# A change to a kernel

A Trainium2 kernel in Tile for eight cores. Each change is traced through the code before it is run; then its result is given, and at the end why.

## The inputs

From the reference program:

~~~python
D_MODEL = 1024
BATCH = 1
SEQ = 256
DEPTH = 2
GRID_W = 64
CTX_LEN = 256
N_BRANCH = 4
BRANCH_WIDTH = 256
POOL_WIDTH = 256
POOL_GROUPS = 4
POOL_GROUP_DIM = POOL_WIDTH // POOL_GROUPS
POOL_WINDOWS = (2, 4, 8, 16)
NA_HEADS = 4
NA_HEAD_DIM = 64
NA_WIDTH = NA_HEADS * NA_HEAD_DIM
NA_ROWS = 8
NA_COLS = 16
DIFF_HEADS = 4
DIFF_HEAD_DIM = 32
DIFF_QK_WIDTH = DIFF_HEADS * 2 * DIFF_HEAD_DIM
DIFF_V_WIDTH = DIFF_HEADS * 2 * DIFF_HEAD_DIM
MLA_HEADS = 4
MLA_NOPE_DIM = 64
MLA_ROPE_DIM = 32
MLA_V_DIM = 64
MLA_Q_RANK = 256
MLA_KV_RANK = 128
FFN_HIDDEN = 2816
N_ADA = 9
ROPE_BASE = 10000.0
Q_BLOCK = 128
NORM_EPS = 1e-6
NEG_INF = -1e30
MIX_SPLITS = (POOL_WIDTH, NA_WIDTH, NA_WIDTH, NA_WIDTH, DIFF_QK_WIDTH, DIFF_QK_WIDTH, DIFF_V_WIDTH, MLA_Q_RANK, MLA_KV_RANK, MLA_ROPE_DIM, N_BRANCH * D_MODEL)
MIX_IN_WIDTH = sum(MIX_SPLITS)
kernel_name = 'hybrid_pool_na_diff_mla_dit_block'
~~~

The reference program's inputs, by name, type and shape, before any split over the cores:

~~~text
x: bfloat16 [1, 256, 1024]
c: bfloat16 [1, 1024]
ctx: bfloat16 [1, 256, 1024]
c_ctx: bfloat16 [1024]
ada_w: bfloat16 [2, 1024, 9216]
ada_b: bfloat16 [2, 9216]
norm_g: bfloat16 [2, 3, 1024]
ffn_w_in: bfloat16 [2, 2, 1024, 5632]
ffn_w_out: bfloat16 [2, 2, 2816, 1024]
mix_w_in: bfloat16 [2, 1024, 6304]
pool_w: bfloat16 [2, 4, 64, 64]
pool_scale: bfloat16 [2, 256]
na_rpb: bfloat16 [2, 4, 15, 31]
diff_lambda: bfloat16 [2, 4, 32]
diff_subln_g: bfloat16 [2, 64]
mla_q_norm_g: bfloat16 [2, 256]
mla_kv_norm_g: bfloat16 [2, 128]
mla_w_qb: bfloat16 [2, 256, 384]
mla_w_kvb: bfloat16 [2, 128, 512]
branch_w_out: bfloat16 [2, 4, 256, 1024]
mix_w_out: bfloat16 [2, 1024, 1024]
final_norm_g: bfloat16 [1024]
~~~

## The kernel

This version passes the check below. Parts that the changes do not touch are left out, as marked.

~~~python
import math
import numpy as np
import ml_dtypes
import concourse.bass as bass
from concourse import mybir
BF = mybir.dt.bfloat16
F16 = mybir.dt.float16
F32 = mybir.dt.float32
I32 = mybir.dt.int32
ACT = mybir.ActivationFunctionType
ALU = mybir.AluOpType
AX = mybir.AxisListType
# ... lines 13 to 15 left out
LAT, CTX, HA, HB = 0, 1, 2, 3
# ... lines 17 to 31 left out
def _constants():
# ... lines 33 to 53 left out
    mask = np.full((64, 64), -1e30)
    for j in range(64):
        s = min(max(j - 8, 0), 48)
        mask[63 - j, s:s + 16] = 0.0
    mask = np.tile(mask[:, None, :], (2, 4, 1)).reshape(128, 256)
# ... lines 59 to 67 left out
    return _bf(np.stack([ident, flip, perm], 1)), rope.astype(np.float16), _bf(mask), band.astype(np.float16)
def kernel(tc, ins, outs):
# ... lines 70 to 76 left out
    k_band = nc.inline_tensor(np.ascontiguousarray(c_band), name="k_band")
    pid = nc.partition_id()
    half = pid // 4
    from contextlib import ExitStack
    with ExitStack() as st:
        wp = st.enter_context(tc.sbuf_pool(name="wp", bufs=1))
        ap_ = st.enter_context(tc.sbuf_pool(name="actp", bufs=1))
        pp = st.enter_context(tc.psum_pool(name="pp", bufs=8))
        dp = st.enter_context(tc.tile_pool(name="dp", bufs=1, space=bass.MemoryType.DRAM))
        def ps(shape, dt=F32):
            return pp.tile(shape, dt, tag="ps", name="ps")
        SYNC = mybir.DependencyInfo(mybir.DependencyClass.Sync, mybir.DependencyReason.DATA)
        chain = []
        paced, pacing = [], [False]
        def wload(dst, src, depth=2):
            i = nc.sync.dma_start(out=dst, in_=src)
            if len(chain) >= depth:
                tc.add_manual_dep(i.ins, chain[-depth].ins.name, SYNC, reason="few bulk loads in flight")
            chain.append(i)
            if pacing[0]:
                paced.append(i)
        def pump(k):
            for _ in range(min(k, len(paced))):
                tc.add_manual_dep(paced.pop(0).ins, pe_last[0].ins.name, SYNC, reason="load between exchanges")
        pe_last = [None]
        ET = mybir.EngineType
        st.enter_context(tc.manual_schedule(engines={ET.PE, ET.DVE, ET.Activation}))
        vecA = wp.tile([128, 128], BF, name="vecA")
        vecB = wp.tile([128, 128], BF, name="vecB")
        vecC = wp.tile([32, 128], BF, name="vecC")
        warm = wp.tile([128, 1], F32, name="warm")
        nc.vector.memset(warm[:], 0.0)
        nc.gpsimd.memset(vecC[:], 0.0)
        mats = wp.tile([128, 3, 128], BF, name="mats")
        ident, flip, perm = mats[:, 0, :], mats[:, 1, :], mats[:, 2, :]
        xin = wp.tile([32, 2, 1024], BF, name="xin")
        rows = lambda v: v.rearrange("(k p) -> k p", p=128)
        nc.sync.dma_start(out=vecA[0:8, :], in_=rows(ins["c"][0, :]))
        nc.scalar.dma_start(out=mats[:], in_=k_mats[:, :, :])
        nc.sync.dma_start(out=vecA[8:16, :], in_=rows(ins["c_ctx"][:]))
        nc.scalar.dma_start(out=vecA[16:88, :], in_=rows(ins["ada_b"][0, :]))
        def ada_src(l, lo, n):
            return ins["ada_w"][l, :, :].rearrange("(k p) n -> p k n", p=128)[:, :, bass.ds(pid * n + lo, n)]
        nc.scalar.dma_start(out=xin[:, 0, :], in_=ins["x"][0, :, :])
        nc.scalar.activation(out=warm[:], in_=warm[:], func=ACT.Tanh)
        adawA = wp.tile([128, 8, 256], BF, name="adawA")
        wload(adawA[:], ada_src(0, 0, 256))
        nc.scalar.dma_start(out=xin[:, 1, :], in_=ins["ctx"][0, :, :])
        nc.sync.dma_start(out=vecB[0:48, :], in_=ins["norm_g"][:, :, :].rearrange("l s (k p) -> (l s k) p", p=128))
        def load_ffn(l, f, between=None):
            wi = wp.tile([128, 8, 2, 352], BF, name=f"wi{l}{f}", tag="wi", bufs=2)
            src = ins["ffn_w_in"][l, f, :, :].rearrange("(k p) n -> p k n", p=128)
            for ab in range(2):
                for k2 in range(2):
                    wload(wi[:, 4 * k2:4 * k2 + 4, ab, :], src[:, 4 * k2:4 * k2 + 4, bass.ds(pid * 352 + ab * 2816, 352)])
            if between:
                between()
            wo = wp.tile([128, 3, 1024], BF, name=f"wo{l}{f}", tag="wo", bufs=2)
            so = ins["ffn_w_out"][l, f, :, :]
            wload(wo[:, 0:2, :], so[0:256, :].rearrange("(k p) n -> p k n", p=128))
            wload(wo[0:96, 2, :], so[256:352, :])
            return wi, wo
        def load_mix(l, between=None):
            w = ins["mix_w_in"][l, :, :].rearrange("(k p) n -> p k n", p=128)
            hd = pid % 4
            A = wp.tile([128, 8, 128], BF, name=f"wA{l}", tag="wA")
            wload(A[:, :, 0:64], w[:, :, bass.ds(hd * 64, 64)], 4)
            wload(A[:, :, 64:96], w[:, :, 2176:2208], 4)
            wload(A[:, :, 96:112], w[:, :, bass.ds(pid * 16 + 1792, 16)], 4)
            wload(A[:, :, 112:128], w[:, :, bass.ds(pid * 16 + 1920, 16)], 4)
            kvw = wp.tile([128, 8, 128], BF, name=f"wkvw{l}", tag="wkvw")
            wload(kvw[:], w[:, :, 2048:2176], 4)
            kqv = wp.tile([128, 8, 3, 128], BF, name=f"wkqv{l}", tag="wkqv")
            for i, (o1, o2) in enumerate(((512, 1280), (256, 1024), (768, 1536))):
                wload(kqv[:, :, i, 0:64], w[:, :, bass.ds(hd * 64 + o1, 64)], 3)
                wload(kqv[:, :, i, 64:128], w[:, :, bass.ds(hd * 64 + o2, 64)], 3)
            qb = wp.tile([128, 2, 96], BF, name=f"wqb{l}", tag="wqb")
            wload(qb[:], ins["mla_w_qb"][l, :, :].rearrange("(a p) n -> p a n", a=2), 3)
            kvb = wp.tile([128, 128], BF, name=f"wkvb{l}", tag="wkvb")
            wload(kvb[:], ins["mla_w_kvb"][l, :, :], 3)
# ... lines 157 to 167 stand in the diff
                wload(bw[:, i:i + 2].rearrange("d i h n -> d (i h) n"),
                      ins["branch_w_out"][l, i:i + 2, :, :].rearrange("i (h d) n -> d (i h) n", d=64))
            mo = wp.tile([128, 1024], BF, name=f"wmo{l}", tag="wmo")
            wload(mo[:], ins["mix_w_out"][l, :, :])
            W[f"m{l}"] = dict(A=A, kvw=kvw, kqv=kqv, qb=qb, kvb=kvb, pw=pw, gt=gt, bw=bw, mo=mo)
        W = {}
        adawB = wp.tile([128, 8, 896], BF, name="adawB", tag="adaw")
        def load_adaB():
            for k in range(0, 8, 2):
                wload(adawB[:, k:k + 2, :], ada_src(0, 2048, 896)[:, k:k + 2, :])
        W["f00"] = load_ffn(0, 0, load_adaB)
        nc.sync.dma_start(out=vecB[48:56, :], in_=rows(ins["final_norm_g"][:]))
        nc.sync.dma_start(out=vecB[56:128, :], in_=rows(ins["ada_b"][1, :]))
        nc.sync.dma_start(out=vecC[0:2, :], in_=ins["mla_kv_norm_g"][:, :])
        nc.sync.dma_start(out=vecC[2:6, :], in_=ins["mla_q_norm_g"][:, :].rearrange("l (a p) -> (l a) p", a=2))
        nc.sync.dma_start(out=vecC[6:8, 0:64], in_=ins["pool_scale"][:, :])
        nc.sync.dma_start(out=vecC[8:10, 0:64], in_=ins["diff_subln_g"][:, :])
        zts, bias = [], []
        for l in range(2):
            rp = wp.tile([5, 160], BF, name=f"rp{l}")
            nc.gpsimd.memset(rp[:], 0.0)
            nc.sync.dma_start(out=rp[:, 48:79], in_=ins["na_rpb"][l, 0, bass.ds(half * (-2) + 6, 5), :])
            zt = dp.tile([5, 160], BF, name=f"zt{l}")
            zts.append((rp, zt))
        rope = wp.tile([128, 2, 256], F16, name="rope")
        ropeq = wp.tile([128, 2, 128], F16, name="ropeq")
        mask = wp.tile([128, 256], BF, name="mask")
        band = wp.tile([128, 2, 128], F16, name="band")
        dlam = wp.tile([128, 2, 4, 32], BF, name="dlam")
        def load_tables():
            for rp, zt in zts:
                nc.sync.dma_start(out=zt[:], in_=rp[:])
            nc.sync.dma_start(out=rope[:], in_=k_rope[:, :, :])
            nc.sync.dma_start(out=ropeq[:], in_=k_rope[:, :, bass.ds(half * 128, 128)])
            nc.sync.dma_start(out=mask[:], in_=k_mask[:, :])
            nc.sync.dma_start(out=band[:], in_=k_band[bass.ds(pid, 1), :, :, :].rearrange("o p a n -> p (o a) n"))
            nc.sync.dma_start(out=dlam[:].rearrange("p l a n -> p (l a n)"),
                                in_=ins["diff_lambda"][:, :, :].rearrange("l a n -> (l a n)").partition_broadcast(128))
            for l, (rp, zt) in enumerate(zts):
                b = wp.tile([128, 4, 64], BF, name=f"nab{l}")
                for rl in range(2):
                    src = zt[:].copy()
                    src = bass.AP(tensor=src.tensor, offset=src.offset + (1 - rl) * 160,
                                  ap=[[1, 64], [160, 4], [1, 64]])
                    nc.sync.dma_start(out=b[rl * 64:(rl + 1) * 64, :, :], in_=src)
                bias.append(b)
            pacing[0] = True
        load_mix(0, load_tables)
        W["f01"] = load_ffn(0, 1)
        adaw1 = wp.tile([128, 8, 1152], BF, name="adaw1", tag="adaw")
        for k in range(8):
            wload(adaw1[:, k, :], ada_src(1, 0, 1152)[:, k, :])
        W["f10"] = load_ffn(1, 0)
        load_mix(1)
        W["f11"] = load_ffn(1, 1)
        ones = wp.tile([128, 128], BF, name="ones")
        nc.vector.memset(ones[:], 1.0 / 1024)
        epst = wp.tile([128, 32], BF, name="epst")
        e_hi = float(np.float32(1.6e-5).astype(ml_dtypes.bfloat16))
        nc.gpsimd.memset(epst[0:64], e_hi)
        nc.gpsimd.memset(epst[64:128], 1.6e-5 - e_hi)
        on128 = wp.tile([128, 1], BF, name="on128")
        nc.gpsimd.memset(on128[:], 1.0 / 128)
        on256 = wp.tile([128, 1], BF, name="on256")
        nc.gpsimd.memset(on256[:], 1.0 / 256)
        warmsrc = wp.tile([128, 512], BF, name="warmsrc")
        nc.gpsimd.memset(warmsrc[:], 0.0)
        ident16 = wp.tile([128, 128], F16, name="ident16")
        nc.vector.tensor_copy(out=ident16[:], in_=ident)
        st.enter_context(tc.manual_schedule(engines={ET.Pool}))
        pv = ps([128, 128], BF)
        nc.tensor.transpose(pv[:, 0:88], vecA[0:88, :], ident[0:88, 0:88])
        vA = wp.tile([128, 128], F32, name="vA")
        nc.vector.tensor_copy(out=vA[:, 0:88], in_=pv[:, 0:88])
        th = wp.tile([128, 16], F32, name="th")
        nc.scalar.activation(out=th[:], in_=vA[:, 0:16], func=ACT.Tanh, scale=0.5)
        sl = wp.tile([128, 16], F32, name="sl")
        nc.vector.scalar_tensor_tensor(out=sl[:], in0=th[:], scalar=1.0, in1=vA[:, 0:16], op0=ALU.add, op1=ALU.mult)
        sc = wp.tile([128, 8, 2], F16, name="sc")
        nc.vector.tensor_scalar(out=sc[:].rearrange("p k s -> p s k"), in0=sl[:].rearrange("p (s k) -> p s k", s=2),
                                scalar1=0.5, scalar2=None, op0=ALU.mult)
        vB = wp.tile([128, 128], F32, name="vB")
        vC = wp.tile([128, 32], F32, name="vC")
        gq = wp.tile([128, 4], F32, name="gq")
        gkv = wp.tile([128, 2], F32, name="gkv")
        subg = wp.tile([64, 2], F32, name="subg")
        qscale = wp.tile([128, 1], F32, name="qscale")
        nc.gpsimd.memset(qscale[0:64], 0.125)
        nc.gpsimd.memset(qscale[64:128], sq32)
        neglam = wp.tile([128, 2], F32, name="neglam")
        def small_late():
            pvB = ps([128, 128], BF)
            nc.tensor.transpose(pvB[:], vecB[:], ident)
            nc.vector.tensor_copy(out=vB[:, 48:128], in_=pvB[:, 48:128])
            pv = ps([128, 32], BF)
            nc.tensor.transpose(pv[:], vecC[:], mats[0:32, 0, 0:32])
            nc.vector.tensor_copy(out=vC[:], in_=pv[:])
            nc.vector.tensor_scalar(out=gq[:], in0=vC[:, 2:6], scalar1=RC * 96 ** -0.5, scalar2=None, op0=ALU.mult)
            nc.vector.tensor_scalar(out=gkv[:], in0=vC[:, 0:2], scalar1=RC, scalar2=None, op0=ALU.mult)
            for l in range(2):
                li = 0.8 - 0.6 * math.exp(-0.3 * l)
                nc.vector.tensor_scalar(out=subg[:, l:l + 1], in0=vC[0:64, 8 + l:9 + l], scalar1=1.0 - li, scalar2=None, op0=ALU.mult)
# ... lines 270 to 285 stand in the diff
            y = ap_.tile(shape, F32, tag=key + "y", name="rsy")
            t = ap_.tile(shape, F32, tag=key + "t", name="rst")
            r = ap_.tile(shape, F32, tag=key + "r", name="rsr")
            def fill():
                if pend:
                    pend.pop(0)()
            nc.vector.tensor_scalar(out=y[:].bitcast(I32), in0=x.bitcast(I32), scalar1=-0.5, scalar2=MAGIC,
                                    op0=ALU.mult, op1=ALU.add)
            fill()
            nc.vector.tensor_tensor(out=t[:], in0=y[:], in1=x, op=ALU.mult)
            fill()
            nc.vector.tensor_tensor(out=t[:], in0=t[:], in1=y[:], op=ALU.mult)
            fill()
            nc.vector.scalar_tensor_tensor(out=t[:], in0=t[:], scalar=RB, in1=t[:], op0=ALU.add, op1=ALU.mult)
            fill()
            nc.vector.scalar_tensor_tensor(out=r[:], in0=t[:], scalar=RA, in1=y[:], op0=ALU.add, op1=ALU.mult)
            return r
        pend = []
        def flush():
            while pend:
                pend.pop(0)()
# ... lines 307 to 324 stand in the diff
            for j in range(b0 // 8, b0 // 8 + n):
                s = j // 3
                v = ev[:, j * 8 - b0:j * 8 - b0 + 8, :]
                if j % 3 == 0:
                    mods[l, j] = v
                    continue
                t = wp.tile([128, 8, 2], F32, name=f"mod{l}{j}")
                if j % 3 == 1:
                    g = vB[:, (l * 3 + s) * 8:(l * 3 + s) * 8 + 8]
                    nc.vector.scalar_tensor_tensor(out=t[:], in0=v, scalar=1.0, in1=bc(g.unsqueeze(2), [128, 8, 2]),
                                                   op0=ALU.add, op1=ALU.mult)
                else:
                    nc.vector.tensor_scalar(out=t[:], in0=v, scalar1=0.5 if s == 1 else 0.25, scalar2=None, op0=ALU.mult)
                mods[l, j] = t[:]
        h = [None] * 4
        def enter(t):
            p = ps([128, 8, 32], BF)
            for k in range(8):
                nc.tensor.transpose(p[:, k, :], xin[:, t, k * 128:(k + 1) * 128], ident[0:32, 0:32])
            h[t] = ap_.tile([128, 8, 32], F32, tag=f"h{t}", name="h", bufs=2)[:]
            nc.vector.tensor_copy(out=h[t], in_=p[:])
        sn = ["lat", "ctx", "lat", "ctx"]
        TK = [32, 32, 16, 16]
        MD = [0, 1, 0, 0]
        def buf(t, name, n, dt, bufs=1):
            b = ap_.tile([128, n * 32], dt, tag=f"{name}{t % 2}", name=name, bufs=bufs)
            return b[:, 0:n * TK[t]]
        NOSYNC = mybir.DependencyInfo(mybir.DependencyClass.NoSync, mybir.DependencyReason.DATA)
        def send_part(t, part):
            rv = buf(t, "rv", 64, F16).rearrange("p (r n) -> p r n", r=8)
            with tc.collective(replica_groups=G8, shared_outs=[rv], sems=1, stream=sn[t]) as cc:
                inc = cc.remote_dma_broadcast_einops(rv, part.rearrange("p s k f -> p s (k f)"),
                                                     remote_sem=cc.sems[0], rearrange="R p S f -> S p R f")
                cc.wait_inc(cc.sems[0], inc, acquire=[rv])
            return rv
        hsq = [None] * 4
        def square(t):
            hsq[t] = buf(t, "sq", 8, BF).rearrange("p (k f) -> p k f", k=8)
            nc.scalar.activation(out=hsq[t], in_=h[t], func=ACT.Square)
        hss = [None] * 4
        def scaled(t, S):
            hs = buf(t, "hs", 8, F32).rearrange("p (k f) -> p k f", k=8)
            nc.vector.tensor_tensor(out=hs, in0=h[t], in1=bc(S.unsqueeze(2), [128, 8, TK[t]]), op=ALU.mult)
            hss[t] = hs
        def step_R(t, rv, l, s, loads=0):
            p = ps([128, 8, TK[t]])
            for r in range(8):
                pe_last[0] = nc.tensor.matmul(p[:].rearrange("p k f -> p (k f)"), lhsT=ident, rhs=rv[:, r, :], start=r == 0, stop=r == 7)
            pump(loads)
            hn = buf(t, "h", 8, F32, 2).rearrange("p (k f) -> p k f", k=8)
            nc.vector.tensor_tensor(out=hn, in0=h[t], in1=p[:], op=ALU.add)
            h[t] = hn
            square(t)
            scaled(t, vB[:, 48:56] if l == 2 else mods[l, 3 * s + 1][:, :, MD[t]])
        def stats(t):
            n = TK[t]
            p = ps([128, n])
            nc.tensor.matmul(p[:], lhsT=ones[:], rhs=epst[:, 0:n], start=True, stop=False)
            for k in range(8):
                nc.tensor.matmul(p[:], lhsT=ones[:], rhs=hsq[t][:, k, :], start=False, stop=k == 7)
            return rsqrt([128, n], p[:], f"r{t}")
        def normed(t, shift):
            hs = hss[t]
            xn = buf(t, "xn", 8, F16).rearrange("p (k f) -> p k f", k=8)
            rb = bc(stats(t)[:].unsqueeze(1), [128, 8, TK[t]])
            if shift is None:
                nc.vector.scalar_tensor_tensor(out=xn, in0=hs, scalar=RC, in1=rb, op0=ALU.mult, op1=ALU.mult)
            else:
                nc.vector.scalar_tensor_tensor(out=hs, in0=hs, scalar=RC, in1=rb, op0=ALU.mult, op1=ALU.mult)
                nc.vector.tensor_tensor(out=xn, in0=hs, in1=bc(shift.unsqueeze(2), [128, 8, TK[t]]), op=ALU.add)
            return xn
        def step_T(t, l, s):
            return gather_u(t, normed(t, mods[l, 3 * s][:, :, MD[t]]))
        def gather_u(t, xn):
            u = buf(t, "u", 64, F16).rearrange("p (r k f) -> p r k f", r=8, k=8)
            with tc.collective(replica_groups=G8, shared_outs=[u], sems=1, stream=sn[t]) as cc:
                inc = cc.remote_dma_broadcast_einops(u, xn, remote_sem=cc.sems[0], repeat="R p k f -> S p R k f")
                cc.wait_inc(cc.sems[0], inc, acquire=[u])
            return u
        def evac_part(part, ct, p, gate, t):
# ... lines 405 to 411 left out
        def warmup(n):
            p = ps([128, 512])
            for _ in range(n):
                nc.tensor.matmul(p[:], lhsT=ident, rhs=warmsrc[:], start=True, stop=True)
        def ffn(t, l, f, u):
# ... lines 417 to 419 left out
            for m in range(3):
                mm = 128 if m < 2 else 96
                p = ps([128, 2, n])
                for ab in range(2):
# ... lines 424 to 426 left out
                    if ab == 1:
                        tt = ap_.tile([128, 256], F32, tag="ftt", name="ftt", bufs=2)[:, 0:n]
                        nc.scalar.activation(out=tt[0:mm], in_=p[0:mm, 0, :], func=ACT.Tanh, scale=0.5)
                        def act1(tt=tt, p=p, mm=mm):
                            nc.vector.scalar_tensor_tensor(out=tt[0:mm], in0=tt[0:mm], scalar=1.0, in1=p[0:mm, 0, :], op0=ALU.add, op1=ALU.mult)
# ... lines 432 to 436 left out
                    yield
# ... lines 438 to 440 left out
            for hf in range(2):
                if hf == 0:
                    pa = [ps([128, 2, n]) for _ in range(2)]
# ... lines 444 to 458 left out
                if hf == 1:
                    rvs[t] = send_part(t, part)
                yield
        rvs = [None] * 4
        def mix_proj(t, l, u, kv_only, M):
# ... lines 464 to 466 left out
            def A():
# ... lines 468 to 470 left out
                    nc.tensor.matmul(pA[0:n], lhsT=w["A"][:, k, 0:n], rhs=u[:, :, k, :], start=k == 0, stop=k == 7)
                if t == LAT:
# ... lines 473 to 478 left out
                nc.scalar.activation(out=(M["kr"] if t == LAT else M["km"])[64:96, :], in_=pA[64:96], func=ACT.Copy)
# ... lines 480 to 504 left out
            def Q():
                qT = M["qT"] = ap_.tile([128, 128], F16, tag=f"qT{t}", name="qT")
                pq = ps([128, 128])
                for k in range(8):
                    nc.tensor.matmul(pq[:], lhsT=w["kqv"][:, k, 1, :], rhs=u[:, bass.ds(half * 4, 4), k, :], start=k == 0, stop=k == 7)
# ... lines 510 to 524 left out
        def rotate(x, table, n, key):
            p2 = ps([128, n])
            nc.tensor.matmul(p2[64:128], lhsT=perm[64:128, 64:128], rhs=x[64:128], start=True, stop=True)
            ta = ap_.tile([128, n], F32, tag=key + "ta", name="ta")
            tb = ap_.tile([128, n], F32, tag=key + "tb", name="tb")
            nc.gpsimd.tensor_tensor(out=ta[64:128], in0=x[64:128], in1=table[64:128, 0, :], op=ALU.mult)
            nc.vector.tensor_tensor(out=tb[64:128], in0=p2[64:128], in1=table[64:128, 1, :], op=ALU.mult)
            nc.vector.tensor_tensor(out=x[64:128], in0=ta[64:128], in1=tb[64:128], op=ALU.add)
        nc_last = [None]
        dve_last = [None]
        def gates(t, l, u, M):
            w = W[f"m{l}"]
            tg = M["tg"] = ap_.tile([128, 4, 256], F32, tag=f"tg{t}", name="tg")
            for i2 in range(2):
                p = ps([128, 2, 256])
                for i in range(2):
                    for k in range(8):
                        nc_last[0] = nc.tensor.matmul(p[:, i, :], lhsT=w["gt"][:, k, i2 * 2 + i, :], rhs=u[:, :, k, :], start=k == 0, stop=k == 7)
                    if i == 0:
                        yield
                nc.scalar.activation(out=tg[:, 2 * i2:2 * i2 + 2, :], in_=p[:], func=ACT.Tanh, scale=0.5)
                yield
        def mla_kv(t, l, M):
# ... lines 548 to 559 left out
            yield
            if t == LAT:
# ... lines 562 to 567 left out
            yield
        def mla_q(t, l, M):
            w = W[f"m{l}"]
            mq = M["mq"]
            mqd = mq[:, :, bass.ds(half * 128, 128)]
# ... lines 573 to 575 left out
            for a in range(2):
                nc.vector.tensor_scalar(out=xq[:, a, :], in0=mq[:, a, bass.ds(half * 128, 128)],
                                        scalar1=gq[:, 2 * l + a:2 * l + a + 1], scalar2=None, op0=ALU.mult)
            yield
# ... lines 580 to 589 left out
            yield
            if t == LAT:
                rotate32(qm, qm, ropeq, 128, "q")
            yield
        def rotate32(x, y, table, n, key):
            p2 = ps([96, n])
            nc.tensor.matmul(p2[64:96], lhsT=perm[64:96, 64:96], rhs=x[64:96], start=True, stop=True)
            ta = ap_.tile([128, n], F32, tag=key + "ta", name="ta")
            tb = ap_.tile([128, n], F32, tag=key + "tb", name="tb")
            nc.gpsimd.tensor_tensor(out=ta[64:96], in0=x[64:96], in1=table[64:96, 0, :], op=ALU.mult)
            nc.vector.tensor_tensor(out=tb[64:96], in0=p2[64:96], in1=table[64:96, 1, :], op=ALU.mult)
            nc.vector.tensor_tensor(out=y[64:96], in0=ta[64:96], in1=tb[64:96], op=ALU.add)
        class Softmax:
            def __init__(self, parts, nk, row=None):
# ... lines 604 to 616 left out
                nc.scalar.activation(out=self.P[:, 0:nk], in_=self.p[:, 0:nk], func=ACT.Exp, bias=nm[:],
# ... lines 618 to 638 left out
        class Attention:
            def __init__(self, t, l, Ms):
                self.t, self.l, self.Ms, self.M, self.w = t, l, Ms, Ms[t], W[f"m{l}"]
                self.srcs = [LAT, CTX] if t == LAT else [CTX]
# ... lines 643 to 662 left out
            def scores(self, q, kname, lo, hi, with_bias=False):
                parts = []
                for i, s in enumerate(self.srcs):
                    mms = []
                    if with_bias and s == LAT:
                        mms.append((flip, bias[self.l][:].rearrange("p i j -> p (i j)")))
# ... lines 669 to 683 left out
            def F(self, job):
                self.P[job].fin(neglam[:, self.l:self.l + 1] if job == "d1" else None)
# ... lines 686 to 692 left out
            def O(self, job):
# ... lines 694 to 699 left out
                else:
# ... lines 701 to 708 left out
                    nc.vector.tensor_scalar(out=x[:], in0=ss[:], scalar1=1.0 / 64, scalar2=1e-6, op0=ALU.mult, op1=ALU.add)
                    r = rsqrt([128, 1], x[:], "rdf")
                    self.on = ap_.tile([128, 64], F16, tag=f"on{self.t}", name="on")
# ... lines 712 to 716 left out
            def send(self):
                t = self.t
                ys = ap_.tile([64, 8, 3, 128], F16, tag=f"ys{t}", name="ys", bufs=1)
                with tc.collective(replica_groups=G8, shared_outs=[ys[:]], sems=1, stream=sn[t]) as cc:
                    inc = cc.remote_dma_broadcast_einops(ys[:], self.y[:], remote_sem=cc.sems[0], repeat="R d b q -> S d R b q")
                    cc.wait_inc(cc.sems[0], inc, acquire=[ys[:]])
                self.M["ys"] = ys
            def send_mla(self):
                t = self.t
                ys = ap_.tile([64, 8, 128], F16, tag=f"ysm{t}", name="ysm", bufs=1)
                with tc.collective(replica_groups=G8, shared_outs=[ys[:]], sems=1, stream=sn[t] + "m") as cc:
                    inc = cc.remote_dma_broadcast_einops(ys[:], self.ym[:], remote_sem=cc.sems[0], repeat="R d q -> S d R q")
                    cc.wait_inc(cc.sems[0], inc, acquire=[ys[:]])
                self.M["ysm"] = ys
        def merge(t, l, M):
            w = W[f"m{l}"]
            f0 = 16 if t == HB else 0
            fs = slice(f0, f0 + TK[t])
            n = 8 * TK[t]
            ys = M["ys"][:].rearrange("d g b (r f) -> d g b r f", f=32)
            ysm = M["ysm"][:].rearrange("d g (r f) -> d g r f", f=32)
            tg = M["tg"][:].rearrange("p b (r f) -> p b r f", f=32)
            gate = mods[l, 5]
            early = t >= HA
            acc = None
            def proj(x, start, stop):
                for ct in order:
                    nc.tensor.matmul(dst[ct], lhsT=w["mo"][:, ct * 128:(ct + 1) * 128], rhs=x,
                                     start=start and ct in first, stop=stop, skip_group_check=True)
            for i in range(4):
                p = ps([128, 8, TK[t]])
                for hh in range(4):
                    rhs = ys[:, hh:hh + 5:4, i, :, fs] if i < 3 else ysm[:, hh:hh + 5:4, :, fs]
                    nc.tensor.matmul(p[:].rearrange("p r f -> p (r f)"), lhsT=w["bw"][:, i, hh, :], rhs=rhs, start=hh == 0, stop=hh == 3)
                last_z = early and i == 3
                z = ap_.tile([128, 256], F16 if last_z else F32, tag="z16" if last_z else "z", name="z", bufs=2 if last_z else 3)[:, 0:n]
                nc.vector.scalar_tensor_tensor(out=z.rearrange("p (r f) -> p r f", r=8), in0=tg[:, i, :, fs], scalar=1.0, in1=p[:],
                                               op0=ALU.add, op1=ALU.mult)
                if acc is None:
                    acc = z
                elif not last_z:
                    if i == (2 if early else 3):
                        nz = ap_.tile([128, 256], F16, tag="mrg", name="mrg")[:, 0:n]
                    else:
                        nz = ap_.tile([128, 256], F32, tag="zacc", name="zacc", bufs=2)[:, 0:n]
                    nc.vector.tensor_tensor(out=nz, in0=acc, in1=z, op=ALU.add)
                    acc = nz
                if early and i == 2:
                    pq = [ps([128, 2, n]) for _ in range(4)]
                    dst = [pq[ct // 2][:, ct % 2, :] for ct in range(8)]
                    order, first = (0, 2, 1, 3, 4, 6, 5, 7), (0, 2, 4, 6)
                    proj(acc, True, False)
                yield
            part = buf(t, "part", 64, F16).rearrange("p (s k f) -> p s k f", s=8, k=8)
            if early:
                proj(z, False, True)
                for ct in order:
                    evac_part(part, ct, dst[ct], gate, t)
            else:
                for c4 in range(2):
                    pq = [ps([128, 2, n]) for _ in range(2)]
                    for c in range(4):
                        ct = c4 * 4 + c
                        nc.tensor.matmul(pq[c // 2][:, c % 2, :], lhsT=w["mo"][:, ct * 128:(ct + 1) * 128], rhs=acc, start=True, stop=True)
                    for c in (0, 2, 1, 3):
                        evac_part(part, c4 * 4 + c, pq[c // 2][:, c % 2, :], gate, t)
            rvs[t] = send_part(t, part)
            yield
        def final(t):
            x = t - HA
            xn = normed(t, None)
            po = [ps([16, 512], F16) for _ in range(2)]
            for k in range(8):
                nc.tensor.transpose(po[k // 4][:, k % 4 * 128:k % 4 * 128 + 128], xn[:, k, :], ident16[:])
            ot = wp.tile([16, 1024], BF, name=f"ot{x}")
            nc.vector.tensor_copy(out=ot[:, 0:512], in_=po[0][:])
            nc.scalar.activation(out=ot[:, 512:1024], in_=po[1][:], func=ACT.Copy)
            fin = wp.tile([128, 1024], BF, name=f"fin{x}")
            with tc.collective(replica_groups=G8, shared_outs=[fin[:]], sems=1, stream=sn[t]) as cc:
                inc = cc.remote_dma_broadcast_einops(fin[:], ot[:], remote_sem=cc.sems[0], repeat="R q f -> S (R q) f")
# ... lines 797 to 806 stand in the diff
        warmup(7)
# ... lines 808 to 814 stand in the diff
        u[LAT] = gather_u(LAT, xn)
        enter(CTX)
        square(CTX)
# ... lines 818 to 843 stand in the diff
            if l == 0:
                small_late()
            run(g)
            Ms = [{}, {}]
            pl = mix_proj(LAT, l, u[LAT], False, Ms[0])
            gl = gates(LAT, l, u[LAT], Ms[0])
            pl.A()
            pl.K()
            pl.KV()
            step_R(CTX, rvs[CTX], l, 1, 2 if l == 0 else 0)
            pl.copies()
            pl.Q()
            kl, ql = mla_kv(LAT, l, Ms[0]), mla_q(LAT, l, Ms[0])
            al = Attention(LAT, l, Ms)
            u[CTX] = step_T(CTX, l, 1)
            run(kl, 1)
            pl.V()
# ... lines 861 to 878 stand in the diff
            pc.A()
            pc.copies()
            al.S("d0")
            run(gl, 1)
            run(kc, 1)
            al.S("d1")
            al.S("na")
            al.pool3()
            if not last:
                pc.Q()
            pc.V()
            al.F("d0")
            al.F("d1")
            al.S("mla")
            al.T(["d0", "d1"], False)
            al.F("na")
            if not last:
                gc = gates(CTX, l, u[CTX], Ms[1])
                ac = Attention(CTX, l, Ms)
                qc = mla_q(CTX, l, Ms[1])
                run(gl)
                run(gc, 1)
                run(qc, 1)
            al.T(["na"], True)
            al.F("mla")
            pump(3)
            al.O("d")
            al.O("na")
            if not last:
                ac.S("d0")
                ac.S("d1")
                run(qc, 1)
            al.T(["mla"], True)
            if last:
                run(gl)
            else:
                ac.S("na")
                run(gc, 1)
                ac.pool1()
            al.post()
            al.send()
            if not last:
                ac.F("d0")
                ac.F("d1")
            al.O("mla")
            al.send_mla()
            if not last:
                run(qc)
                run(gc, 1)
            if last:
                warmup(3)
                gA, gB = (merge(t, l, Ms[0]) for t in (HA, HB))
                for t in (HA, HB):
                    h[t] = h[LAT][:, :, 16 * (t - HA):16 * (t - HA) + 16]
                run(gA)
                run(gB, 4)
                step_R(HA, rvs[HA], l, 2)
                run(gB)
                uA = step_T(HA, l, 2)
                step_R(HB, rvs[HB], l, 2)
                warmup(2)
                uB = step_T(HB, l, 2)
                warmup(2)
                run(ffn(HA, l, 1, uA))
                g = ffn(HB, l, 1, uB)
                run(g, 5)
                step_R(HA, rvs[HA], 2, 0)
                run(g)
                final(HA)
                warmup(1)
                step_R(HB, rvs[HB], 2, 0)
                warmup(2)
                final(HB)
                break
            ac.S("mla")
            ac.T(["d0", "d1"], False)
            pump(5)
            zl, zc = merge(LAT, l, Ms[0]), merge(CTX, l, Ms[1])
            run(gc, 1)
            ac.F("na")
            ac.T(["na"], True)
            ac.F("mla")
            ac.O("d")
            ac.T(["mla"], True)
            ac.pool2()
            ac.O("na")
            run(zl, 2)
            ac.pool3()
            ac.post()
            ac.send()
            run(zl, 1)
            ac.O("mla")
# ... lines 971 to 991 stand in the diff
~~~

## The check

Each version is built for the chip and then run in the instruction-level simulator with its race detector on. The run must end, and the outputs must be finite and agree with the reference within bounds. A version can fail by a data race, a semaphore race, a deadlock, NaN or inf, wrong values, a read of memory that it has not written, or a refusal by the build. The simulator fills memory that was never written with NaN and refuses most reads of bytes that still belong to an earlier tile. Tile gives a tile its slot at its first write; tiles of one tag take their slots in the order in which the code first writes them, while other ready work may be reordered; a deadlock over slots is found when the kernel is built.

## Change 1, to the kernel above

~~~diff
--- before.py
+++ after.py
@@ -157,11 +157,9 @@
             pw = wp.tile([64, 64], BF, name=f"wpw{l}", tag="wpw")
             wload(pw[:], ins["pool_w"][l, 0, :, :])
             gt = wp.tile([128, 8, 4, 128], BF, name=f"wg{l}", tag="wg")
-            for i in range(2):
-                wload(gt[:, :, i, :], w[:, :, bass.ds(pid * 128 + 2208 + 1024 * i, 128)])
             if between:
                 between()
-            for i in range(2, 4):
+            for i in range(4):
                 wload(gt[:, :, i, :], w[:, :, bass.ds(pid * 128 + 2208 + 1024 * i, 128)])
             bw = wp.tile([64, 4, 4, 128], BF, name=f"wbw{l}", tag="wbw")
             for i in range(0, 4, 2):
@@ -270,16 +268,16 @@
         def small_later():
             lamp = wp.tile([128, 4, 32], F32, name="lamp")
             lams = wp.tile([128, 4], F32, name="lams")
-            nc.vector.tensor_tensor(out=lamp[:], in0=dlam[:].rearrange("p l (a b) n -> p (l a) b n", b=2)[:, :, 0, :],
+            nc.gpsimd.tensor_tensor(out=lamp[:], in0=dlam[:].rearrange("p l (a b) n -> p (l a) b n", b=2)[:, :, 0, :],
                                     in1=dlam[:].rearrange("p l (a b) n -> p (l a) b n", b=2)[:, :, 1, :], op=ALU.mult)
             nc.vector.tensor_reduce(out=lams[:], in_=lamp[:], axis=AX.X, op=ALU.add)
             lame = wp.tile([128, 4], F32, name="lame")
             nc.scalar.activation(out=lame[:], in_=lams[:], func=ACT.Exp)
             for l in range(2):
                 li = 0.8 - 0.6 * math.exp(-0.3 * l)
-                nc.vector.scalar_tensor_tensor(out=neglam[:, l:l + 1], in0=lame[:, 2 * l + 1:2 * l + 2], scalar=-li,
+                nc.gpsimd.scalar_tensor_tensor(out=neglam[:, l:l + 1], in0=lame[:, 2 * l + 1:2 * l + 2], scalar=-li,
                                                in1=lame[:, 2 * l:2 * l + 1], op0=ALU.add, op1=ALU.subtract)
-                nc.vector.tensor_tensor(out=bias[l][:].rearrange("p i j -> p (i j)"),
+                nc.gpsimd.tensor_tensor(out=bias[l][:].rearrange("p i j -> p (i j)"),
                                         in0=bias[l][:].rearrange("p i j -> p (i j)"), in1=mask[:], op=ALU.add)
         MAGIC, RB, RA, RC = float(1597403007), -3.3037609538705417, 4.906230774912005, 0.3842469402153102
         def rsqrt(shape, x, key):
@@ -307,18 +305,22 @@
         def bc(apv, shape):
             return apv.to_broadcast(shape)
         mods = {}
+        aevs = {}
         def ada_mm(w, n, key):
             p = ps([128, n, 2])
             for i in range(n):
                 for k in range(8):
                     nc.tensor.matmul(p[:, i, :], lhsT=w[:, k, i * 128:(i + 1) * 128], rhs=sc[:, k, :], start=k == 0, stop=k == 7)
+                if i % 3 == 2 and i < n - 1:
+                    yield
             mine = wp.tile([128, n, 2], F32, name="amine" + key)
             nc.vector.tensor_copy(out=mine[:], in_=p[:])
             every = wp.tile([128, 8, n, 2], F32, name="aall" + key)
             with tc.collective(replica_groups=G8, shared_outs=[every[:]], sems=1, stream="ada") as cc:
                 inc = cc.remote_dma_broadcast_einops(every[:], mine[:], remote_sem=cc.sems[0], repeat="R p j s -> S p R j s")
                 cc.wait_inc(cc.sems[0], inc, acquire=[every[:]])
-            return every
+            aevs[key] = every
+            yield
         def ada_fin(l, every, n, b0, bv):
             ev = every[:].rearrange("p r j s -> p (r j) s")
             nc.vector.tensor_tensor(out=ev, in0=ev, in1=bc(bv.unsqueeze(2), [128, 8 * n, 2]), op=ALU.add)
@@ -797,10 +799,14 @@
                 cc.wait_inc(cc.sems[0], inc, acquire=[fin[:]])
             nc.sync.dma_start(out=out[0, :, :].rearrange("(r x q) f -> x r q f", x=2, q=16)[x], in_=fin[:])
         u = [None, None]
+        def run(g, n=99):
+            for _ in range(n):
+                if next(g, "end") == "end":
+                    return
         enter(LAT)
         square(LAT)
         rL = stats(LAT)
-        aev = ada_mm(adawA, 2, "0a")
+        run(ada_mm(adawA, 2, "0a"))
         pvB = ps([128, 48], BF)
         nc.tensor.transpose(pvB[:], vecB[0:48, :], ident[0:48, 0:48])
         nc.vector.tensor_copy(out=vB[:, 0:48], in_=pvB[:])
@@ -808,7 +814,7 @@
         r0 = rL
         hs0 = buf(LAT, "hs", 8, F32).rearrange("p (k f) -> p k f", k=8)
         nc.vector.scalar_tensor_tensor(out=hs0, in0=h[LAT], scalar=RC, in1=bc(r0[:].unsqueeze(1), [128, 8, 32]), op0=ALU.mult, op1=ALU.mult)
-        ada_fin(0, aev, 2, 0, vA[:, 16:32])
+        ada_fin(0, aevs["0a"], 2, 0, vA[:, 16:32])
         nc.vector.tensor_tensor(out=hs0, in0=hs0, in1=bc(mods[0, 1][:, :, LAT].unsqueeze(2), [128, 8, 32]), op=ALU.mult)
         xn = buf(LAT, "xn", 8, F16).rearrange("p (k f) -> p k f", k=8)
         nc.vector.tensor_tensor(out=xn, in0=hs0, in1=bc(mods[0, 0][:, :, LAT].unsqueeze(2), [128, 8, 32]), op=ALU.add)
@@ -818,26 +824,22 @@
         scaled(CTX, mods[0, 1][:, :, CTX])
         u[CTX] = step_T(CTX, 0, 0)
         warmup(4)
-        def run(g, n=99):
-            for _ in range(n):
-                if next(g, "end") == "end":
-                    return
         for l in range(2):
             last = l == 1
             g = ffn(LAT, l, 0, u[LAT])
             if l == 1:
                 run(g, 3)
-                step_R(CTX, rvs[CTX], 1, 0, 7)
+                step_R(CTX, rvs[CTX], 1, 0, 10)
                 run(g, 1)
                 u[CTX] = step_T(CTX, 1, 0)
             else:
                 run(g, 6)
-                aev = ada_mm(adawB, 7, "0b")
-                ada_fin(0, aev, 7, 16, vA[:, 32:88])
+                run(ada_mm(adawB, 7, "0b"))
+                ada_fin(0, aevs["0b"], 7, 16, vA[:, 32:88])
             run(g)
             g = ffn(CTX, l, 0, u[CTX])
             run(g, 3)
-            step_R(LAT, rvs[LAT], l, 1, 4 if last else 0)
+            step_R(LAT, rvs[LAT], l, 1, 10 if last else 0)
             run(g, 1)
             u[LAT] = step_T(LAT, l, 1)
             run(g, 2)
@@ -861,18 +863,18 @@
             pl.rot_k()
             run(gl, 1)
             pl.rot_q()
+            if not last:
+                small_later()
             al.pool1()
             run(gl, 1)
             run(ql, 1)
             run(kl, 1)
             al.pool2()
             run(ql, 1)
-            if not last:
-                small_later()
             pc = mix_proj(CTX, l, u[CTX], last, Ms[1])
             pc.KV()
             pc.K()
-            pump(9)
+            pump(11 if l == 0 else 9)
             run(ql)
             kc = mla_kv(CTX, l, Ms[1])
             run(kc, 1)
@@ -971,21 +973,28 @@
             ac.send_mla()
             run(zl, 1)
             run(gc)
+            warmup(4)
             run(zl)
+            warmup(2)
             run(zc, 4)
-            step_R(LAT, rvs[LAT], l, 2, 3)
+            step_R(LAT, rvs[LAT], l, 2)
             run(zc)
             u[LAT] = step_T(LAT, l, 2)
-            aev = ada_mm(adaw1, 9, "1")
-            step_R(CTX, rvs[CTX], l, 2, 3)
+            warmup(6)
+            step_R(CTX, rvs[CTX], l, 2)
             g = ffn(LAT, l, 1, u[LAT])
             run(g, 1)
             u[CTX] = step_T(CTX, l, 2)
+            ga = ada_mm(adaw1, 9, "1")
+            for _ in range(3):
+                run(g, 1)
+                run(ga, 1)
+            run(ga)
             run(g)
-            ada_fin(1, aev, 9, 0, vB[:, 56:128])
+            ada_fin(1, aevs["1"], 9, 0, vB[:, 56:128])
             g = ffn(CTX, l, 1, u[CTX])
             run(g, 3)
-            step_R(LAT, rvs[LAT], 1, 0, 7)
+            step_R(LAT, rvs[LAT], 1, 0, 5)
             run(g, 1)
             u[LAT] = step_T(LAT, 1, 0)
             run(g)
~~~

### Trace

**Step 1. The hunks in order.**
- load_mix: all four `gt[:, :, i, :]` loads now follow `between()`. Touches tag "wg", `chain` and `paced`.
- small_later: one `tensor_tensor`, two `scalar_tensor_tensor` and two bias adds move from vector to gpsimd. Tiles `lamp`, `neglam`, `bias[l]`.
- ada_mm becomes a generator that leaves its result in `aevs[key]`. Its PSUM tile, tag "ps", lives across yields.
- `run` is defined earlier, and "0a" is driven through it.
- `ada_fin(0, aevs["0a"], ...)` replaces the use of `aev`.
- The old `run` goes. "0b" is driven whole, and pump counts become 10 and 10 in layer 1.
- small_later moves ahead of `al.pool1()`, and the pump there becomes 11 for l = 0.
- The tail of layer 0 gains warmups, loses pumps 3 and 3, interleaves "1" with the latent ffn, and pumps 5 instead of 7.

**Step 2. How many loads are paced?** `load_tables` ends with `pacing[0] = True`, so every later wload enters `paced`. In the old order mix(0) contributed gt2, gt3, bw 2, mo 1 = 5. It now contributes gt 4, bw 2, mo 1 = 7. Then f01 gives 4 + 2 = 6 (items 8-13), adaw1 gives 8 (14-21), and f10 gives 6 (22-27). mix(1) gives A 4, kvw 1, kqv 6, qb, kvb, pw, gt 4, bw 2, mo = 21 (28-48). f11 gives 6 (49-54). The total is 54.

**Step 3. Does each load's pump come before its first reader in PE order?** PE is manually ordered, so a load tied to a matmul later than its reader would be a cycle.
- `step_R(CTX, ..., 2 if l == 0 else 0)` releases items 1-2, gt0 and gt1. The generator `gl` exists by then, but its first `run(gl, 1)` stands after `pl.rot_k()`, later in the code.
- The two following runs of `gl` read gt index 0, then index 1. Index 2 is read by the third `run(gl, 1)`, after `al.S("d0")`.
- `pump(11)` stands before that and releases items 3-13: gt2, gt3, bw, mo, all of f01. The printed assignment to `pe_last` is in step_R, earlier still. The gt reads close here.
- `pump(3)` then `pump(5)` release 14-16 and 17-21, exactly adaw1, ahead of `ga`.

**Step 4. The layer 1 pumps.** `step_R(LAT, rvs[LAT], 1, 0, 5)` releases 22-26: four wi parts of f10 and the first wo part. Item 27, `wo[0:96, 2]`, remains. Is it read before its pump? In l = 1, `run(g, 3)` covers three of the six yields of ffn's `m`/`ab` loop, which is the input half. Then `step_R(CTX, rvs[CTX], 1, 0, 10)` releases 27-36. The `hf` loop follows all six yields. Some ffn matmul lines are left out, but the output projection belongs to that later loop, so item 27 is in time.

Items 33-36 are four of the six kqv loads. `step_R(LAT, ..., 10)` releases 37-46: the last kqv, qb, kvb, pw, gt, one bw. `pl.A()` and `pl.K()` come after that. The 9 of `pump(11 if l == 0 else 9)` covers 47-54, bw, mo and f11, before merge and the last ffn. 46 + 9 = 55 is at least 54, so nothing stays unpaced.

**Step 5. Slots and chain under the new pacing.** `wi` has two slots: f10 takes f00's, whose readers ended with `ffn(CTX, 0, 0)`. f11 takes f01's, read last by the context ffn at the end of layer 0, before the l = 1 pump. wA, wkqv and wg hold one slot each, and their layer 0 readers precede the releases in layer 1. adaw1 follows adawB, whose matmuls ran in the first ffn. A chain edge goes only to `chain[-depth]`, an earlier item pumped no later. No edge points forward of a reader.

**Step 6. Are the gpsimd operands legal?** `lamp`, `dlam`, `lame`, `neglam`, `bias` and `mask` are all wp tiles in SBUF, so the rule that GPSIMD cannot reach PSUM, stated by the Trainium skill (PSUM — Partial Sum Buffer), is not touched. The lamp shape is [128, 4, 32], bf16 in and fp32 out. The bias add is [128, 256] bf16 on both inputs. `scalar_tensor_tensor` with an immediate on [128, 1] fp32 is a plain elementwise form. The Trainium skill does not say that GPSIMD takes or refuses that opcode, so a small risk stays open. The result is the same arithmetic: (lame1 - li) - lame0.

**Step 7. Does small_later on Pool make a cycle?** Pool order is manual by now. The chain is Pool lamp, DVE `tensor_reduce`, ACT Exp, Pool neglam. Each waits only on an earlier line, and PE, DVE, ACT and Pool all keep code order, so a wait always points backward. dlam's load stands in load_tables before pacing is set. The Pool instructions in between do not read partitions another core wrote: every operand keeps partition p to p. Tile places the semaphores.

Moved earlier, do its readers still follow? neglam is read in `al.F("d1")` and bias in `al.S("na")`, both later. The `bias` list was filled when `load_mix(0, load_tables)` was called.

**Step 8. The generator.** For n = 2, `i % 3 == 2` never holds. The result is stored and the one yield ends a step, and `run` goes on to "end". For n = 7, yields fall after i = 2 and 5, and the driver runs all the way. For n = 9, yields fall after 2 and 5. At i = 8 the test `i < n - 1` is false, so the third `run(ga, 1)` does i = 6-8, the copy, the collective and `aevs["1"]`. `ada_fin(1, aevs["1"], 9, ...)` follows, with 72 columns of vB for 8·9. Every printed use of `aev` is replaced, and `run` precedes its first call.

**Step 9. PSUM of the suspended tile.** Each i is a complete start/stop group before the yield, so a later start in that bank clears only bits that are no longer needed, as the Trainium skill (PSUM — Partial Sum Buffer) describes for `first_mm`. The ffn writes other tiles, hence other banks. Live at once: ga's p, ffn p for m = 0 and m = 1, and possibly a stats tile, about 4 of 8. Even if act1 is deferred in `pend`, two ffn tiles stay within that count. ga's copy on DVE needs only PE matmuls already issued. No slot deadlock.

**Step 10. Warmups and collectives.** `warmup` writes its own [128, 512] fp32 tile, 2048 bytes, one bank, from memset sources. Nothing reads it and it does not set `pe_last`. At warmup(4), merge has at most its p for i = 3 unread. The ada collective moves after `step_T(CTX, l, 2)` on its own stream, in the same order on all cores. `send_part` of that ffn comes later. mods[1, ...] are first needed by `step_R(LAT, ..., 1, 0, 5)`, after ada_fin.

**Step 11. Weighing.** No fault was met. The riskiest new access is the late gt load against `gates`. It is closed by `pump(11 if l == 0 else 9)` standing before the third `run(gl, 1)`, and by step_R's 2 before the first. What remains open is the gpsimd `scalar_tensor_tensor` in the builder, and some left-out lines. The forecast is a pass.

Verdict before the run: it passes the check (chance of passing: 86 in 100).

### Result

The version was refused by the build.

~~~text
ValueError: I-939: Engine Pool is invalid for TensorScalarPtr instruction. Must be DVE. A scalar_tensor_tensor runs only on the Vector engine (DVE), and the compiler refuses the program. Use nc.vector.scalar_tensor_tensor
~~~

## Trying a fix

Steps 6 and 11 left exactly this open. The refused instruction is the `nc.gpsimd.scalar_tensor_tensor` that writes `neglam` in `small_later`, the only printed one on gpsimd; step 1 miscounts it as two, being one call in a loop over two layers. It has to return to `nc.vector`.

~~~diff
--- before.py
+++ after.py
@@ -276,5 +276,5 @@
             for l in range(2):
                 li = 0.8 - 0.6 * math.exp(-0.3 * l)
-                nc.gpsimd.scalar_tensor_tensor(out=neglam[:, l:l + 1], in0=lame[:, 2 * l + 1:2 * l + 2], scalar=-li,
+                nc.vector.scalar_tensor_tensor(out=neglam[:, l:l + 1], in0=lame[:, 2 * l + 1:2 * l + 2], scalar=-li,
                                                in1=lame[:, 2 * l:2 * l + 1], op0=ALU.add, op1=ALU.subtract)
                 nc.gpsimd.tensor_tensor(out=bias[l][:].rearrange("p i j -> p (i j)"),
~~~

The vector form is the one the passing version used, with the same operands, so the refusal should go. The `lamp` product and the bias adds are `tensor_tensor` calls, a form already printed on gpsimd in `rotate`, and they stay on Pool. DVE now waits for the Exp at this earlier place, behind only earlier code lines. The remaining risk is a second fault in the paced loads or the interleaved `ga`, which the build refusal could have hidden. Chance of passing: 86 in 100.

The patched version passed the check.

The run confirms that moving `neglam` back to `nc.vector` cures the fault for the check; the patched version was not run on a chip. It gives up Pool for `neglam` alone; the `lamp` product and bias adds stay there. No other printed line needs mending. One correction: "step 1 miscounts it as two" is false. The loop over two layers unrolls, so step 1 rightly counts two instructions from one call, as with its two bias adds.

## Why change 1 failed

The deciding rule comes from the build message: a `scalar_tensor_tensor` is accepted on the Vector engine alone. Operand memory, shapes, dtypes and order play no part, because the opcode itself is barred on Pool. Before the change the `neglam` line stood on `nc.vector`, as does every other printed `scalar_tensor_tensor`, and that protected it. The `tensor_tensor` calls that moved with it are allowed on Pool.

On a chip. The build refuses this version, so no program exists and nothing reaches a chip.

The trace in hindsight. Steps 6 and 11 saw the right open question but weighed it too lightly. Step 6 called the call "a plain elementwise form", judged it by SBUF placement and shape, and treated a missing refusal as near-permission. The printed code gave a hint: the Pool compute that it shows before the change is `memset` and `tensor_tensor`, as in `rotate`. The moved form was therefore one that the printed code showed nowhere on that engine. The hint is no proof, but it called for a larger risk.

Step 10 says that `warmup` reads "memset sources", which is true of `warmsrc` but not of its `lhsT=ident`. That is part of `mats`, which a DMA fills from `k_mats`. Nothing turns on that slip. The paced-load counts of steps 2 to 4, 54 in all, hold on recount. The patched version passed with the new load order, pump counts and interleaved `ga` in place, so the refusal hid no second fault that the check finds.

To carry over. When a change moves an instruction to another engine, check that the opcode itself is allowed there, separately from its memory and shapes. A `scalar_tensor_tensor` must stay on the Vector engine, even where a `tensor_tensor` may go to Pool.
